# A change to a kernel

A Trainium2 kernel in raw Bass. Each change is traced through the code before it is run; then its result is given, and at the end why.

## The inputs

From the reference program:

~~~python
D_MODEL = 1024
BATCH = 1
SEQ = 512
DEPTH = 1
CHUNK = 64
N_META = 16
PAD = CHUNK - N_META
A_KDIM = 128
A_HEADS = D_MODEL // A_KDIM
A_FDIM = A_HEADS * A_KDIM
A_WIDTH = D_MODEL // 2
A_VDIM = A_WIDTH // A_HEADS
POOL_WINDOWS = (2, 4, 8, 16)
B_GROUPS = 4
B_WIDTH = D_MODEL // 2
B_GDIM = B_WIDTH // B_GROUPS
N_BRANCH = 2
SPLITS = (A_FDIM, 2 * A_FDIM, 2 * A_FDIM + A_WIDTH, 2 * A_FDIM + 2 * A_WIDTH,
          2 * A_FDIM + 2 * A_WIDTH + B_WIDTH, 2 * A_FDIM + 2 * A_WIDTH + B_WIDTH + D_MODEL)
IN_COLS = 2 * A_FDIM + 2 * A_WIDTH + B_WIDTH + N_BRANCH * D_MODEL
D_FF = ((8 * D_MODEL // 3 + 127) // 128) * 128
CONV_W = 3
EPS = 1e-6
DEPTH_2 = 2
HEAD_DIM = 64
N_Q_HEADS = 12
N_KV_HEADS_A = 4
N_MEM_HEADS = 4
N_MEM = 256
MIX_WIDTH = (N_Q_HEADS + N_MEM_HEADS) * HEAD_DIM
W_IN_A = (N_Q_HEADS + 2 * N_KV_HEADS_A + N_MEM_HEADS) * HEAD_DIM
W_IN_B = (3 * N_Q_HEADS + N_MEM_HEADS) * HEAD_DIM
WINDOW = 128
BLOCK = 128
GRID_W = 64
NA_ROWS_MAX = 8
NA_COLS = 16
def setup_inputs(seed=0):
    out = dict(first_inputs(seed))
    for name, value in second_inputs(seed + 1).items():
        if name != "x":
            out[name + "_2"] = value
    return out
def setup_inputs(seed=0):
    import zlib
    import numpy as np
    out = dict(_drawn_inputs(seed))
    spreads = {}
    factors = {'b_f': 8.0,
     'head_norm_g': 2.733,
     'conv_b': 8.0,
     'norm_mix_2': 6.479,
     'norm_ffn_2': 2.726,
     'norm_mem_2': 8.0,
     'norm_final_2': 2.875,
     'sink_a_2': 4.831}
    for name, (base, spread) in spreads.items():
        noise = np.random.default_rng([zlib.crc32(name.encode()), seed]).standard_normal(out[name].shape)
        drawn = base * np.exp(spread * noise) if base else spread * noise
        out[name] = __import__('jax').numpy.asarray(drawn.astype(out[name].dtype))
    for name, factor in factors.items():
        out[name] = (out[name] * factor).astype(out[name].dtype)
    return out
~~~

## The kernel

This version passes the check below. Parts that the changes do not touch are left out, as marked.

~~~python
from contextlib import ExitStack
import concourse.bass as bass
from concourse import mybir
from concourse.alu_op_type import AluOpType as ALU
ACT = mybir.ActivationFunctionType
AX = mybir.AxisListType
F32 = mybir.dt.float32
F32R = mybir.dt.float32r
U8 = mybir.dt.uint8
P = 128
D = 1024
KD = D // P
# ... lines 13 to 30 left out
HD = 64
VS = HD + 1
QH = 12
KVA = 4
MH = 4
AH = QH + MH
# ... lines 37 to 43 left out
def columns():
    at, n = {}, 0
    for name, width in (("lb0", 8), ("lb1", 8), ("norm1", 8), ("b_f", 8), ("head_g", 4), ("pool_scale", 4),
                        ("norm2", 8), ("conv_w", 3 * FT), ("conv_b", FT), ("final_g", 8), ("mix_g", 16),
                        ("ffn_g", 16), ("mem_g", 8), ("out_g", 8), ("sink", QH)):
        at[name] = n
# ... lines 50 to 52 left out
def constant_columns():
    at, n = {}, 0
    for name, width in (("ident", P), ("ones", P), ("eps", 1), ("slopes", QH), ("pair_ones", P), ("restart", T1),
                        ("first_counts", 64)):
        at[name] = n
# ... lines 58 to 60 left out
def build(nc, t):
    pc, cc = columns(), constant_columns()
    ctx = ExitStack()
    with ctx:
# ... lines 65 to 67 left out
        def sb(at, name, shape, dt=F32):
            size = 1 if dt == U8 else 4
            for n in shape[1:]:
                size *= n
            x = nc.alloc_sbuf_tensor_at(name, shape, dt, offset=at[0])
            at[0] += (size + 31) // 32 * 32
            return x
# ... lines 75 to 93 left out
        at = [region]
# ... lines 95 to 102 left out
        at = [first_rows]
# ... lines 104 to 111 left out
        at = [scratch]
# ... lines 113 to 120 left out
        at = [scratch + 5 * 4 * T1]
# ... lines 122 to 124 left out
        at = [region + 2 * HEADS * 4 * T1]
        mix_hi = sb(at, "mix_hi", [P, KD, T1], F32R)
        mix_lo = sb(at, "mix_lo", [P, KD, T1], F32R)
        at = [region]
# ... lines 129 to 138 left out
        k_lo_unused = region + 4 * SEQ * (AH + QH + KVA)
        at = [k_lo_unused]
# ... lines 141 to 144 left out
        ur, vr = cv[0], cv[1]
        memory_end = at[0]
        assert at[0] <= scratch
        out_rows = sb([ffn_end], "out_rows", [P, CHUNKS, D])
        at = [scratch + 5 * 4 * T1]
        mk_hi = sb(at, "mk_hi", [P, MH, NMEM], F32R)
# ... lines 151 to 161 stand in the diff
        y_heads = sb([region], "y_heads", [P, AH, SEQ])
        k_hi = sb(at, "k_hi", [P, QH, SEQ], F32R)
        k_lo = sb(at, "k_lo", [P, QH, SEQ], F32R)
        v_tok = sb(at, "v_tok", [P, 4, QH * VS])
        assert at[0] <= scratch
        scaled_heads = [sb([scratch + i * 4 * 2 * T1], f"scaled_heads{i}", [P, 2, SEQ]) for i in range(2)]
# ... lines 168 to 174 left out
        at = [fixed[0] - 2 * 4 * KD * T1]
# ... lines 176 to 183 left out
        at = [scratch]
# ... lines 185 to 193 left out
        sc0 = sb(at, "sc0", [META, CONV - SEQ])
        st = sb(at, "st", [P, 4, VD])
        dec = sb(at, "dec", [P, 4])
        vh = sb(at, "vh", [P, CHUNKS, VD])
        vh0 = sb(at, "vh0", [META, VD])
        spare = sb(at, "spare", [P, 1])
# ... lines 200 to 205 stand in the diff
            return ps[i][:, :, 0:CONV // 2]
        def late(x):
            return x[:, QLO:T1]
        def two(x):
            return x.rearrange("p (b n) -> p b n", b=2)
        masks = all_masks[:, 0:LEVELS * P].rearrange("p (g l b) -> p g l b", g=2, l=LEVELS)
# ... lines 212 to 219 left out
        def halves(x, l):
            h = 2 ** l
            v = x[:, META:T1].rearrange("p (n s h) -> p n s h", s=2, h=h)
            return v[:, :, 0, :], v[:, :, 1, :], v[:, :, 0, h - 1:h].to_broadcast([P, SEQ // (2 * h), h])
        def first_left(x, l):
            h = 2 ** l
            v = x[:, META:KEYS].rearrange("p (n s h) -> p n s h", s=2, h=h)
            return v[:, :, 0, :], v[:, :, 0, h - 1:h].to_broadcast([P, P // h, h])
        def last_left(x, l):
            h = 2 ** l
            v = x[:, KEYS:T1].rearrange("p (c n s h) -> p c n s h", c=2, s=2, h=h)
            return v[:, :, ::-1, 0, ::-1], v[:, :, ::-1, 0, h - 1:h].to_broadcast([P, 2, P // (2 * h), h])
# ... lines 232 to 240 left out
        def last_keys():
            return chunked(kk[:, KEYS:], 2)[:, :, ::-1]
        def chunked(x, n):
            return x.rearrange("p (c t) -> p c t", c=n)
# ... lines 245 to 260 left out
        pools = stage("pool", "step", "ready", "sum", "free")
        mx = stage("mx", "clear", "ln", "scan", "sub", "exp", "mul_r", "mul_l", "k", "kd_sub", "kd_exp", "log_k", "less", "qe_exp",
                   "qe", "turn", "score_read", "kdt", "meta", "states", "vh", "o", "o_read")
        oas = stage("oa", "sq", "inv", "scaled", "z", "hi", "lo", "last_lo", "pin_lo", "sum")
# ... lines 265 to 270 left out
            def at(self, name, count):
                return self.sems[name], count + self.base[name]
# ... lines 273 to 280 left out
        n1 = stage("first", "clear", "sq", "sq_last", "inv", "root", "meta_z", "turned", "hi", "lo", "wide", "factor", "scaled",
                   "scaled_hi", "scaled_lo")
        RAW_HEADS = 3
        late_counts = {"z": 0, "z_hi": KD, "z_lo": KD, "sq": KD, "acc": KD + 1, "sum": 1, "root": 1, "inv": 6, "wide": 1,
# ... lines 285 to 296 left out
        att_counts = {"mk_hi": 1, "mk_lo": 1, "scaled": 10, "q_hi": 10, "q_lo": 10, "va": 1, "vd": 1, "v23": 1, "s": 4 * AH, "ls": 4 * AH, "neg": AH, "exp": 4 * AH, "t": 4 * AH,
                      "pa": 3 * AH, "pd": AH, "y": AH, "sum": QH, "inv": AH, "out": AH, "bias": QH,
                      "turned": KD, "hi": KD, "lo": KD}
        ATT_START = {"s": 12, "ls": 12, "t": 12, "pa": 1, "pd": 1, "y": 2, "out": 3, "bias": 3}
        atts = rounds("att", att_counts, {**att_counts, "sum": 0, "scaled": 14, "q_hi": 14, "q_lo": 14, "va": 2, "vd": 2}, start=ATT_START)
        last = stage("last", "sq", "acc", "z", "turned", "rows", "add", "sum", "root", "inv", "out_dve", "out_pool", "out_act")
# ... lines 303 to 317 left out
        UNITS, WIDTHS = {}, []
# ... lines 319 to 343 left out
        TURNED = ((slice(0, 7 * HD), slice(HD, SEQ)), (slice(7 * HD, SEQ), slice(0, HD)))
# ... lines 345 to 364 left out
        def y_slot(head):
            return chunked(y_heads[:, head // 2 * 2, :], 4)[:, :, head % 2 * HD:(head % 2 + 1) * HD]
        def y_bank(r):
            return (ps[1][:, 0, :], ps[0][:, 1, :], ps[0][:, 0, :])[r][:, 0:4 * VS]
        def values_of(x, h0, heads):
            return x[:, h0 * VS:(h0 + heads) * VS].rearrange("p (h d) -> p h d", h=heads)[:, :, 0:HD]
        def by_head(x):
            return x.rearrange("p (h d) -> p h d", d=HD)
# ... lines 373 to 379 left out
        HALF_SEQ, DONE = SEQ // 2, (KD - 1) * P
# ... lines 381 to 384 left out
            return (ur, vr)[m % 2]
        def last_scale(c):
            return stat[:, 5, c:c + 1]
        def span(memory, b, l):
            return (0, NMEM) if memory or l else ((P, 2 * P), (0, 3 * P), (0, 3 * P), (0, 2 * P))[b]
        def key_block(memory, b, j, l):
# ... lines 391 to 398 stand in the diff
        def conv_outs(s):
            if s == 0:
                return [(ps[0][:, b, 0:CONV // 2], T1 - CONV + b * CONV // 2, CONV // 2) for b in range(2)]
            return [(ps[1][:, 0, 0:SEQ], META, SEQ)]
        def token_scale(l, c):
            return stat[:, (12, 5)[l], c:c + 1]
        def h_tile(tokens, k):
            return late(H[:, k, :]) if tokens == CONV else H[:, k, META:]
        def peeled(eng, count, body, this, after):
            if this == after:
                with eng.Fori(0, count) as i:
                    body(i, this)
            else:
                with eng.Fori(0, count - 1) as i:
# ... lines 413 to 423 left out
        def _(sp):
# ... lines 425 to 446 left out
            for first, c0 in ((0, 2 * D + 2 * WIDTH), (4, 2 * D + WIDTH)):
                with sp.Fori(0, 2) as i:
                    n = UNITS["pinog"] + first + 2 * i
# ... lines 450 to 479 left out
            def downs_and_memory():
                w_down = t["w_down"][0]
                for u, (kind, m) in enumerate(MERGED):
# ... lines 483 to 489 left out
                    else:
                        load(n, s, cols(w, MH * HD, 4, 4 * (m % 2), MH * HD), 4, MH * HD)
# ... lines 492 to 496 left out
            for l in range(2):
                w = (t["w_in_a_2"], t["w_in_b_2"])[l][0]
                qkw = (QH + (KVA, QH)[l]) * HD
                vw = (KVA, QH)[l] * HD
# ... lines 501 to 509 left out
                n, kt, width = UNITS[f"v{l}"], (4, 2)[l], (KVA * HD, 384)[l]
# ... lines 511 to 515 left out
                if l == 1:
                    with sp.Fori(0, QH // 3 - 1) as g:
# ... lines 518 to 529 left out
        def _(pool):
# ... lines 531 to 536 left out
            pool.wait_ge(n1["factor"], 2)
# ... lines 538 to 545 left out
            pool.memset(pin[:, :, 0:PADC], 0.0).then_inc(pools["step"], 1)
            pool.wait_ge(masks_ready, 1)
            pool.memset(pool_a[:, :], 0.0).then_inc(pools["step"], 1)
            pool.memset(pool_b[:, :], 0.0).then_inc(pools["step"], 1)
            steps = 3
            for g, w in enumerate(WINDOWS):
                pool.wait_ge(ps_free[g % 2], FREED["pinog"][g % 2] + 2 + g // 2)
                src, lag = pin[:, g, :], 1
                for r in range(g + 1):
                    dst = (pool_a, pool_b)[r % 2]
                    pool.wait_ge(pools["step"], steps)
                    pool.tensor_tensor(dst[:, lag:], src[:, lag:], src[:, 0:PADC + T1 - lag], ALU.add)\
                        .then_inc(pools["step"], 1)
                    steps += 1
                    src, lag = dst[:, :], 2 * lag
                pool.wait_ge(pools["step"], steps)
                c0 = cc["first_counts"] + 16 * g
                pool.tensor_tensor(src[:, PADC:PADC + 16], src[:, PADC:PADC + 16], con[:, c0:c0 + 16], ALU.mult)\
                    .then_inc(pools["step"], 1)
                pool.tensor_scalar(src[:, PADC + 16:], src[:, PADC + 16:], 1.0 / w, 1.0, ALU.mult, ALU.mult)\
                    .then_inc(pools["step"], 1)
                steps += 2
                pool.wait_ge(pools["step"], steps)
# ... lines 569 to 581 left out
            def low(src, hi, lo, done):
                pool.tensor_tensor(lo, src, hi.bitcast(F32), ALU.subtract).then_inc(done, 1)
# ... lines 584 to 600 left out
            for x, heads in ((v_tok, QH), (mv, MH)):
                for c in range(4):
                    pool.memset(x[:, c, :].rearrange("p (h d) -> p h d", h=heads)[:, :, HD:VS], 1.0)\
                        .then_inc(ones_set, 1)
            for l in range(2):
# ... lines 606 to 608 left out
                def biases(h, g, r):
                    if l == 0:
                        if h >= 3:
                            pool.wait_ge(*s.at("ls", 4 * h - 8))
                        pool.tensor_tensor(bias[l][r][:, 0:3 * P], att_con[:, 0:3 * P],
                                           con[:, bass.ds(cc["slopes"] + h, 1)].to_broadcast([P, 3 * P]),
                                           ALU.mult).then_inc(s["bias"], 1)
                    else:
                        pool.wait_ge(rpb_loaded[r], 16 * g + 16)
                        pool.wait_ge(*s.at("ls", 4 * h - 8))
                        for v in range(3):
                            mask = att_con[:, 3 * P + 4 * HB * v:3 * P + 4 * HB * (v + 1)]
                            x = pool.tensor_tensor(
                                blocked(bias[l][r][:, v * NMEM:(v + 1) * NMEM]), blocked(rpb_raw[r][:, :]),
                                mask.rearrange("p (n o c) -> p n o c", o=1, c=HB).to_broadcast([P, 4, GRID_R, HB]),
# ... lines 624 to 628 left out
                for h in range(2, QH):
# ... lines 630 to 632 left out
            for half in range(2):
                c = 2 * half + 1
                pool.wait_ge(last["inv"], 6 * half + 6)
                done = (DONE, 4 * P)[half]
                pool.tensor_scalar(out_rows[:, c, 0:done], out_rows[:, c, 0:done], last_scale(c), 1.0,
                                   ALU.mult, ALU.mult).then_inc(last["out_pool"], 1)
        @block.scalar
        def _(act):
# ... lines 641 to 683 left out
            act.activation(row_scale[:, 0:KEYS + P], ps[3][:, 0, 0:KEYS + P], ACT.Copy).then_inc(n1["factor"], 1)
            act.activation(row_scale[:, KEYS + P:], ps[3][:, 1, 0:P], ACT.Copy).then_inc(n1["factor"], 1)
# ... lines 686 to 732 left out
            def log_keys(h):
# ... lines 734 to 736 left out
                act.activation(chunked(B[:, KEYS:], 2), last_keys(), ACT.Ln, bias=tiny[:, :]).then_inc(mx["log_k"], 1)
# ... lines 738 to 740 left out
            act.activation(lbc[:, 2:4, :], lbc[:, 0:2, :], ACT.Exp).then_inc(lb_step, 1)
# ... lines 742 to 759 left out
            def expo(h, l):
                x = x_of(h, l)[:, :]
                act.wait_ge(mx["sub"], h * LEVELS + l + 1)
                act.activation(x, x, ACT.Exp).then_inc(mx["exp"], 1)
            def first_decays(h):
# ... lines 765 to 767 left out
                act.activation(kd[:, :], kd[:, :], ACT.Exp).then_inc(mx["kd_exp"], 1)
# ... lines 769 to 781 left out
            def head(h):
# ... lines 783 to 787 left out
                act.activation(qe[:, :], A[:, META:], ACT.Exp).then_inc(mx["qe_exp"], 1)
                act.activation(dec[:, 0:3], A[:, META + P - 1:META + 3 * P:P], ACT.Exp).then_inc(mx["qe_exp"], 1)
# ... lines 790 to 796 left out
                if h in POOL_HEADS:
                    g = POOL_HEADS.index(h)
                    act.wait_ge(pools["sum"], g + 1)
# ... lines 800 to 805 left out
                act.activation(kdt[:, 1:, :], chunked(ps[2][:, 1, P:], 3), ACT.Copy).then_inc(mx["kdt"], 1)
# ... lines 807 to 820 left out
            def taken(p):
                act.wait_ge(mx["o"], 2 * p + 3)
                for g in range(2):
                    for odd in range(2):
                        act.activation(chunked(qf[g * VD:(g + 1) * VD, 4 * p, META:], CHUNKS)[:, odd::2, :],
                                       chunked(ps[3][odd * VD:(odd + 1) * VD, 0, g * 2 * P:(g + 1) * 2 * P], 2),
# ... lines 827 to 831 left out
            def inverse(p, i):
                act.wait_ge(oas["sum"], p + 1)
# ... lines 834 to 836 left out
                act.activation(late(qf[:, 4 * p + 2, :]), late(qf[:, 4 * p + 2, :]), ACT.Exp, scale=-0.5).then_inc(oas["inv"], 1)
# ... lines 838 to 860 left out
            def residual_squares(name, tokens, sems, g=None, g2=None, order=None):
                n, freed = UNITS[name], FREED[name]
                def one(m, s, width):
                    if sems:
                        act.wait_ge(ps_free[s], freed[s] + 2 + m // 2)
                        hi, x, square = z_tile(z_hi, m, tokens), h_tile(tokens, m), sq[s][:, 0:tokens]
                        if order:
# ... lines 868 to 870 left out
                            for to, blocks in turned_blocks(z):
                                done = act.activation(to, x[:, blocks], ACT.Identity, scale=g(m))
                            done.then_inc(sems["z"], 1)
                            act.wait_ge(*sems.at("z", m + 1))
                            act.activation(hi, z, ACT.Copy).then_inc(sems["z_hi"], 1)
                            for to, blocks in turned_blocks(square):
                                done = act.activation(to, x[:, blocks], ACT.Square)
                            done.then_inc(sems["sq"], 1)
# ... lines 879 to 911 left out
            def merged_squares():
                n, freed, sums = UNITS["down_b"], FREED["down_b"], norm_a0
                for u, (kind, m) in enumerate(MERGED):
                    act.wait_ge(used, n + u + 3)
                    split_hi(n + u + 2, (n + u) % 2, WIDTHS[n + u + 2])
                    if kind == "down":
# ... lines 918 to 920 left out
                        act.activation(z_hi[:, m, 0:SEQ], x, ACT.Identity, scale=lbc[:, 4, m:m + 1])\
                           .then_inc(sums["z_hi"], 1)
                        if m >= 2:
                            act.wait_ge(*sums.at("acc", 2 * m))
                        act.activation(sq[i][:, 0:SEQ], x, ACT.Square).then_inc(sums["sq"], 1)
                        act.activation((ur, vr)[i][:, 0:SEQ], x, ACT.Square, scale=vec("final_g", m))\
                           .then_inc(sums["sq"], 1)
                    elif m % 4 < 2:
                        head = MH * (m // 4) + 2 * (m % 4)
                        for i in range(2):
                            for j in range(2):
                                x = act.activation(mk_raw[j * HD:(j + 1) * HD, head + i, :],
                                                   memory_bank(m)[i * HD:(i + 1) * HD, :], ACT.Copy)
                        x.then_inc(mem_keys, 1)
                    if m == 5 and kind == "mem":
                        late_root(sums, SEQ)
                    elif m == 6 and kind == "mem":
                        act.wait_ge(*sums.at("inv", 9))
                        act.activation(stat[:, 7, 0:4], stat[:, 6, 0:4], ACT.Sqrt).then_inc(sums["root"], 1)
# ... lines 940 to 979 left out
            def ffn(tag, tokens, s, norm, own, before=None, between=None, **scales):
                for b, half in enumerate("ab"):
# ... lines 982 to 985 left out
                    def body(j, width, first=False):
                        jj = b * FH + j
                        if first:
                            late_root(own, CONV if tag == "" else SEQ)
                        split_hi(n + 2 * j + 2, 0, width)
                        if first:
# ... lines 992 to 1018 left out
            def layer(l):
                n, freed = UNITS[f"qk{l}"], FREED[f"qk{l}"]
                queries, keys, s = 6, (2, 6)[l], atts[l]
                def rounded_heads(m):
                    act.wait_ge(*s.at("scaled", m + 1))
                    if m < queries or m >= queries + keys:
                        head = 2 * m if m < queries else 2 * (m - keys)
                        hi, tile = q_pair[0:HD, head:head + 2, :], scaled_heads[m % 2][0:HD, :, :]
                    else:
                        hi, tile = k_hi[:, 2 * (m - queries):2 * (m - queries) + 2, :], scaled_heads[m % 2][:, :, :]
                    if l and (m < queries or m >= queries + keys):
                        for to, of in TURNED:
                            done = act.activation(hi[:, :, to], tile[:, :, of], ACT.Copy)
                    else:
                        done = act.activation(hi, tile, ACT.Copy)
                    done.then_inc(s["q_hi"], 1)
                for m in range(queries + keys + 2):
# ... lines 1036 to 1049 left out
                    for j in range(2):
                        heads = ps[half][j * HD:(j + 1) * HD, 0:1, :]
                        if queries <= m < queries + keys:
                            for rows in (slice(0, HD), slice(HD, P)):
                                x = act.activation(scaled_heads[half][rows, j:j + 1, :], heads, ACT.Copy)
                        else:
                            x = act.activation(scaled_heads[half][0:HD, j:j + 1, :], heads, ACT.Copy, scale=HD ** -0.5)
# ... lines 1057 to 1062 left out
                def values_taken(half, count, width):
                    act.wait_ge(used, n + count * (half + 1) + 2)
                    for c in range(2):
                        x = act.activation(values_of(v_tok[:, c, :], half * width // HD, width // HD),
                                           by_head(v_bank(l, half, c)[:, 0:width]), ACT.Identity, scale=token_scale(l, c))
                    x.then_inc(atts[l]["va"], 1)
                def exps(h, r, memory, blocks):
                    for b in blocks:
                        lo, width = span(memory, b, l)
                        act.activation(ls(r, b)[:, lo:lo + width], ls(r, b)[:, lo:lo + width], ACT.Exp,
                                       bias=neg_max[r][:, b:b + 1])\
# ... lines 1074 to 1082 left out
                def step(h, r, n_, g):
                    mid, back = 1 <= n_ <= AH, 2 <= n_ < AH + 2
                    memory = n_ - 1 >= QH
                    if back:
                        copy(h - 2, n_ - 2 >= QH, 0)
                    if n_ == AH + 1:
                        turned_hi(0)
# ... lines 1090 to 1096 stand in the diff
                        if back:
                            copy(h - 2, n_ - 2 >= QH, b)
                        if n_ == AH + 1:
                            turned_hi(b)
                        if mid:
                            exps(h - 1, (r + 2) % 3, memory, ((1,), (2, 3))[b - 1])
                for half in range((1, 2)[l]):
                    count, width = ((2, KVA * HD), (4, 384))[l]
                    final = half == (0, 1)[l]
                    for i in range(count):
                        m = count * half + i
                        if i == count - 1:
                            if final:
                                step(1, 1, 1, 0)
# ... lines 1111 to 1113 left out
                head_steps(act, step, 2)
# ... lines 1115 to 1125 left out
        def _(dve):
# ... lines 1127 to 1140 left out
                dve.tensor_tensor(yy, y, y, ALU.mult).then_inc(n1["inv"], 1)
                dve.wait_ge(n1["inv"], 3)
                dve.tensor_tensor(f, yy, v, ALU.mult).then_inc(n1["inv"], 1)
                dve.wait_ge(n1["inv"], 4)
                dve.tensor_scalar(f, f, -0.5, 1.5, ALU.mult, ALU.add).then_inc(n1["inv"], 1)
                dve.wait_ge(n1["inv"], 5)
                dve.tensor_tensor(better, y, f, ALU.mult).then_inc(n1["inv"], 1)
# ... lines 1148 to 1150 left out
            dve.tensor_tensor(z_meta[:, :, :], H[:, :, 0:META],
                              par[:, pc["norm1"]:pc["norm1"] + KD].rearrange("p (k o) -> p k o", o=1)
                                 .to_broadcast([P, KD, META]), ALU.mult).then_inc(n1["meta_z"], 1)
# ... lines 1154 to 1167 left out
            dve.tensor_scalar(stat[:, 0, 0:5], stat[:, 6, 0:5], 1.0 / D, EPS, ALU.mult, ALU.add).then_inc(n1["inv"], 1)
# ... lines 1169 to 1178 left out
            def norm_inverse(s, tokens):
                n, width = pieces(tokens)
                v, root, y, yy, f, better = (stat[0:width, i, 0:n] for i in range(6))
                dve.wait_ge(*s.at("sum", 1))
                dve.tensor_scalar(v, ps[2][0:width, 0, 0:n], 1.0 / D, EPS, ALU.mult, ALU.add).then_inc(s["inv"], 1)
# ... lines 1184 to 1186 left out
                dve.tensor_tensor(yy, y, y, ALU.mult).then_inc(s["inv"], 1)
                dve.wait_ge(*s.at("inv", 3))
                dve.tensor_tensor(f, yy, v, ALU.mult).then_inc(s["inv"], 1)
                dve.wait_ge(*s.at("inv", 4))
                dve.tensor_scalar(f, f, -0.5, 1.5, ALU.mult, ALU.add).then_inc(s["inv"], 1)
                dve.wait_ge(*s.at("inv", 5))
                dve.tensor_tensor(better, y, f, ALU.mult).then_inc(s["inv"], 1)
                dve.wait_ge(*s.at("wide", 1))
            def late_mean(s, tokens):
                n, width = pieces(tokens)
                dve.wait_ge(*s.at("sum", 1))
                dve.tensor_scalar(stat[0:width, 0, 0:n], ps[2][0:width, 0, 0:n], 1.0 / D, EPS, ALU.mult, ALU.add)\
                   .then_inc(s["inv"], 1)
            def late_inverse(s, tokens, row=0, done=1, roots=1):
# ... lines 1201 to 1204 left out
                dve.wait_ge(*s.at("inv", done + 1))
                dve.tensor_tensor(yy, y, y, ALU.mult).then_inc(s["inv"], 1)
                dve.wait_ge(*s.at("inv", done + 2))
                dve.tensor_tensor(f, yy, v, ALU.mult).then_inc(s["inv"], 1)
                dve.wait_ge(*s.at("inv", done + 3))
                dve.tensor_scalar(f, f, -0.5, 1.5, ALU.mult, ALU.add).then_inc(s["inv"], 1)
                dve.wait_ge(*s.at("inv", done + 4))
                dve.tensor_tensor(better, y, f, ALU.mult).then_inc(s["inv"], 1)
            n = UNITS["qf"]
            dve.wait_ge(n1["factor"], 2)
# ... lines 1215 to 1243 left out
            def keys(h):
# ... lines 1245 to 1249 left out
                dve.tensor_scalar(last_keys(), chunked(qf[:, 2 * h + 1, KEYS:], 2), lbc[:, 2, h:h + 1],
# ... lines 1251 to 1297 left out
            def key_decays():
                last_two = A[:, META - 2:META].rearrange("p (g o) -> p g o", o=1)[:, ::-1]
                dve.tensor_tensor(chunked(kd[:, 0:2 * META], 2), last_two.to_broadcast([P, 2, META]),
                                  chunked(B[:, 0:META], 1).to_broadcast([P, 2, META]), ALU.add).then_inc(mx["kd_sub"], 1)
                ends = chunked(A[:, META:KEYS], 2)[:, :, P - 1:P].to_broadcast([P, 2, P])
                dve.tensor_tensor(chunked(kd[:, 2 * META:META + KEYS], 2), ends, chunked(B[:, META:KEYS], 2), ALU.add)
                dve.tensor_tensor(kd[:, META + KEYS:], A[:, KEYS + P - 1:KEYS + P].to_broadcast([P, P]),
# ... lines 1305 to 1330 left out
            def head(h):
# ... lines 1332 to 1336 left out
                def take(h, l):
# ... lines 1338 to 1343 left out
                    dve.copy_predicated(taken, mask.to_broadcast([P, 2, 2, P // (2 * w), w]),
# ... lines 1345 to 1443 left out
            def residual(name, tokens, sems, g=None, twice=False, order_in=None, order_out=None):
# ... lines 1445 to 1457 left out
                def square(sums, x, done):
                    dve.wait_ge(*sems.at("sq", done + 1))
                    dve.wait_ge(*sems.at("acc", done + 1 + twice))
# ... lines 1461 to 1501 left out
            def merged_residual():
# ... lines 1503 to 1507 left out
                    dve.tensor_tensor(stat[:, 11, 0:4], stat[:, 5, 0:4], stat[:, 5, 0:4], ALU.mult).then_inc(s["inv"], 1)
# ... lines 1509 to 1521 left out
                for u, (kind, m) in enumerate(MERGED):
# ... lines 1523 to 1527 left out
                    if kind == "down":
# ... lines 1529 to 1533 left out
                        for j, (total, x) in enumerate(((acc, sq[i]), (sig, (ur, vr)[i]))):
                            dve.wait_ge(*s.at("sq", 2 * m + j + 1))
                            dve.wait_ge(*s.at("acc", 2 * m + j + 1))
                            dve.tensor_tensor(total[:, 0:SEQ], total[:, 0:SEQ], x[:, 0:SEQ], ALU.add)\
# ... lines 1538 to 1548 left out
            def last_residual():
# ... lines 1550 to 1560 left out
                for half in range(2):
# ... lines 1562 to 1564 left out
                    dve.tensor_tensor(tile, tile, ps[1][:, half, 0:HALF_SEQ], ALU.add).then_inc(last["add"], 1)
# ... lines 1566 to 1570 left out
                    done = 6 * half
                    dve.wait_ge(last["sum"], half + 1)
                    dve.tensor_scalar(v.rearrange("p (b o) -> p b o", o=1), ps[0][:, :, half:half + 1], 1.0 / D, EPS, ALU.mult, ALU.add).then_inc(last["inv"], 1)
                    dve.wait_ge(last["root"], half + 1)
                    dve.reciprocal(y, root).then_inc(last["inv"], 1)
                    dve.wait_ge(last["inv"], done + 2)
                    dve.tensor_tensor(yy, y, y, ALU.mult).then_inc(last["inv"], 1)
                    dve.wait_ge(last["inv"], done + 3)
                    dve.tensor_tensor(f, yy, v, ALU.mult).then_inc(last["inv"], 1)
                    dve.wait_ge(last["inv"], done + 4)
                    dve.tensor_scalar(f, f, -0.5, 1.5, ALU.mult, ALU.add).then_inc(last["inv"], 1)
                    dve.wait_ge(last["inv"], done + 5)
                    dve.tensor_tensor(better, y, f, ALU.mult).then_inc(last["inv"], 1)
                    dve.wait_ge(last["inv"], done + 6)
# ... lines 1585 to 1587 left out
            def ffn(tag, tokens, s, norm, own, before=None, between=None, **scales):
                for b, half in enumerate("ab"):
# ... lines 1590 to 1593 left out
                    def body(j, width, first=False):
                        jj = b * FH + j
                        if first:
# ... lines 1597 to 1599 left out
                        if first:
# ... lines 1601 to 1657 left out
            def layer(l):
# ... lines 1659 to 1661 left out
                def scaled(m):
                    s_, pair = m % 2, m // 2
                    dve.wait_ge(ps_free[s_], freed[s_] + 2 + pair)
                    rows = P if first_key <= m < first_key + keys else HD
                    tiles = scaled_heads[s_][0:rows, :, :]
                    dve.tensor_tensor(tiles, tiles, att_scale[0:rows, 0:SEQ].rearrange("p (o n) -> p o n", o=1)
                                      .to_broadcast([rows, 2, SEQ]), ALU.mult).then_inc(s["scaled"], 1)
                def rest_heads(m):
                    dve.wait_ge(*s.at("q_hi", m + 1))
                    if m < first_key or m >= first_key + keys:
                        head = 2 * m if m < first_key else 2 * (m - keys)
                        tile, hi = scaled_heads[m % 2][0:HD, :, :], q_pair[0:HD, head:head + 2, :]
                        lo = q_pair[HD:, head:head + 2, :]
# ... lines 1675 to 1677 left out
                    if l and (m < first_key or m >= first_key + keys):
                        for to, of in TURNED:
                            done = dve.tensor_tensor(lo[:, :, to], tile[:, :, of], hi[:, :, to].bitcast(F32), ALU.subtract)
                    else:
                        done = dve.tensor_tensor(lo, tile, hi.bitcast(F32), ALU.subtract)
                    done.then_inc(s["q_lo"], 1)
# ... lines 1684 to 1706 left out
                def values_taken(half, count, width):
# ... lines 1708 to 1711 left out
                    for c in range(2, 4):
                        x = dve.tensor_scalar(values_of(v_tok[:, c, :], half * width // HD, width // HD),
# ... lines 1714 to 1718 left out
                def scored(h, b):
                    dve.wait_ge(*s.at("s", 4 * h + (b + 1)))
                def biased(h, r, b):
                    lo, width = span(False, b, l)
                    at_ = (0, NMEM, NMEM, 2 * NMEM)[b] if l else lo
                    dve.tensor_tensor_reduce(ls(r, b)[:, lo:lo + width], banks(r + b)[:, 0:width],
                                             bias[l][r][:, at_:at_ + width], 1.0, 3 * NEG, ALU.add, ALU.max,
                                             row_max[r][:, b:b + 1]).then_inc(s["ls"], 1)
                def largest(h, r, b):
                    def pairs_of(x):
                        return x.rearrange("p (j k) -> p j k", j=2)
                    dve.tensor_tensor_reduce(pairs_of(ls(r, b)[:, 0:NMEM]), pairs_of(banks(r + b)[:, 0:NMEM]),
                                             ones.rearrange("p (o k) -> p o k", o=1).to_broadcast([P, 2, P]),
                                             1.0, 3 * NEG, ALU.mult, ALU.max, row_max[r][:, b:b + 1])\
# ... lines 1733 to 1738 left out
                def negated(h, r):
                    if l == 0:
                        dve.scalar_tensor_tensor(neg_max[r][:, :], row_max[r][:, :], vec("sink", h), minus[:, :],
                                                 ALU.max, ALU.mult).then_inc(s["neg"], 1)
                    else:
                        dve.scalar_tensor_tensor(neg_max[r][:, :], row_max[r][:, :], -2.0, row_max[r][:, :],
                                                 ALU.mult, ALU.add).then_inc(s["neg"], 1)
                def front_blocks(h, blocks):
                    dve.wait_ge(*s.at("bias", h + 1))
                    dve.wait_ge(*s.at("q_lo", 2 * pairs))
                    for b in blocks:
                        scored(h, b)
                        biased(h, h, b)
                    if 3 in blocks:
                        dve.wait_ge(*s.at("ls", 4 * h + 4))
                        negated(h, h)
                def turned_lo(k):
                    dve.wait_ge(*s.at("hi", k + 1))
# ... lines 1757 to 1763 stand in the diff
                    if front:
                        dve.wait_ge(*s.at("t", 4 * h - 8))
                        if banded:
                            dve.wait_ge(*s.at("bias", h + 1))
                        scored(h, 0)
                    if front:
# ... lines 1770 to 1792 stand in the diff
                    if n_ == AH + 1:
                        turned_lo(0)
                    if back:
                        copy(h - 2, back_memory, 3)
                    if n_ == AH + 1:
                        turned_lo(1)
                        turned_lo(2)
                    if front:
                        summed(h, r, 3)
                        dve.wait_ge(*s.at("ls", 4 * h + 4))
                        if banded:
                            negated(h, r)
                        else:
                            dve.scalar_tensor_tensor(neg_max[r][:, :], row_max[r][:, :], -2.0, row_max[r][:, :],
                                                     ALU.mult, ALU.add).then_inc(s["neg"], 1)
                for half in range((1, 2)[l]):
                    count, width = ((2, KVA * HD), (4, 384))[l]
                    final = half == (0, 1)[l]
                    for i in range(count):
                        m = count * half + i
                        first = 8 * i // count
                        blocks = range(first % 4, first % 4 + 8 // count)
# ... lines 1815 to 1817 left out
                            front_blocks(1, blocks[len(blocks) // 2:])
                        elif final:
                            front_blocks(first // 4, blocks)
                        elif i == count - 1:
                            values_taken(half, count, width)
                        if not final or i < count - 1:
# ... lines 1824 to 1830 stand in the diff
                residual(f"out{l}", SEQ, norm_f[l], lambda k: vec("ffn_g", KD * l + k), order_in=l)
                if l == 0:
                    ffn("0", SEQ, ffn2[0], norm_a1, norm_f0, g=lambda k: vec("mix_g", KD + k), order_out=1)
                else:
                    ffn("1", SEQ, ffn2[1], None, norm_f1)
            layer(0)
            layer(1)
        @block.tensor
        def _(pe):
# ... lines 1840 to 1844 left out
            def products(s, k, w0, rhs_hi, rhs_lo, outs, first, last):
                rounded(s, k, w0, rhs_hi, rhs_lo, outs, first)
                return rest(s, k, w0, rhs_hi, outs, last)
            def rounded(s, k, w0, rhs_hi, rhs_lo, outs, first):
                for rhs, a in ((rhs_hi, first), (rhs_lo, False)):
# ... lines 1850 to 1861 left out
            def gemm(name, tokens, count, hi, lo, kt=KD, tile_ready=None, outs_of=None, after_unit=None, in_unit=None,
                     wide=0, first=0):
                n, freed = UNITS[name], FREED[name]
                def pair(i, tile_ready, outs_of=outs_of):
                    i = i + first
# ... lines 1867 to 1922 left out
            def norm_sum(s, tokens):
# ... lines 1924 to 1928 left out
                x.then_inc(s["sum"], 1)
            def norm_spread(s, tokens, row=5, done=6, bank=0):
                n, width = pieces(tokens)
                pe.wait_ge(*s.at("inv", done))
                for c in range(n):
                    b, lo = divmod(c * width, CONV // 2) if tokens == CONV else (bank, c * width)
                    x = pe.matmul(ps[3][:, b, lo:lo + width], stat[0:width, row, c:c + 1].to_broadcast([width, P]),
                                  ident[0:width, 0:width], start=True, stop=True)
                x.then_inc(s["wide"], 1)
            def factors():
# ... lines 1939 to 1941 left out
                pe.matmul(ps[3][:, 0, 0:META], first_scale(0, META).to_broadcast([META, P]), ident[0:META, 0:META],
                          start=True, stop=True)
                for c in range(CHUNKS):
                    b, lo = divmod(META + c * P, KEYS + P)
                    x = pe.matmul(ps[3][:, b, lo:lo + P], first_scale(c + 1).to_broadcast([P, P]), ident,
# ... lines 1947 to 1957 left out
            gemm("qf", T1, HEADS - RAW_HEADS, z_hi, z_lo, KD, lambda k: pe.wait_ge(n1["scaled_lo"], k + 1), qf_outs,
                 first=RAW_HEADS)
# ... lines 1960 to 2067 left out
            def pair_sum(p, i):
# ... lines 2069 to 2072 left out
                x.then_inc(oas["sum"], 1)
            def pooled(g):
# ... lines 2075 to 2078 left out
                x.then_inc(pools["sum"], 1)
# ... lines 2080 to 2171 left out
            def last_gemm(tile_ready):
# ... lines 2173 to 2181 left out
                def sums(half):
# ... lines 2183 to 2192 left out
                    y.then_inc(last["sum"], 1)
# ... lines 2194 to 2214 left out
                for half in range(2):
                    outs = [(ps[1][:, half, 0:HALF_SEQ], half * HALF_SEQ, HALF_SEQ)]
                    for k in range(FH):
# ... lines 2218 to 2220 left out
                        if half and k == 5:
                            sums(0)
# ... lines 2223 to 2226 left out
                sums(1)
                turn(KD - 1, 1, 2)
            def merged_gemm(tile_ready):
# ... lines 2230 to 2258 left out
                def values(u, m):
# ... lines 2260 to 2263 left out
                    for kk_ in range(4):
# ... lines 2265 to 2270 left out
                        if (m, kk_) == (6, 1):
                            pe.wait_ge(*norm_a0.at("acc", 2 * KD + 2))
                            for i, sums in enumerate((acc, sig)):
                                for c in range(4):
                                    y = pe.matmul(ps[2][:, 0, 4 * i + c:4 * i + c + 1], sums[:, c * P:(c + 1) * P],
                                                  ones[:, 0:1], start=True, stop=True)
                            y.then_inc(norm_a0["sum"], 1)
# ... lines 2278 to 2296 left out
            def layer(l):
# ... lines 2298 to 2309 left out
                count, kt, width = ((2, 4, KVA * HD), (4, 2, 384))[l]
                def scores(h, r, n_, b, kv):
                    memory = n_ >= QH
# ... lines 2313 to 2316 left out
                    head = n_ - QH if memory else kv
                    if l and not memory and b == 3:
                        bank = chunked(bank, 2)
                        hi, rest_ = (chunked(x[:, head, :], 4)[:, ::-3] for x in (hi, rest_))
                    else:
                        hi, rest_ = (x[:, head, lo:lo + width] for x in (hi, rest_))
                    pe.matmul(bank, q_pair[:, n_, b * P:(b + 1) * P], hi, start=True, stop=False)
                    pe.matmul(bank, q_pair[:, n_, b * P:(b + 1) * P], rest_, start=False, stop=True).then_inc(s["s"], 1)
                for half in range((1, 2)[l]):
# ... lines 2326 to 2330 left out
                    for i in range(count):
# ... lines 2332 to 2334 left out
                        scored = 0
                        for group in groups:
                            if group == (3,):
                                pe.wait_ge(ps_free[1], freed[1] + 1)
                            for kk_ in range(kt):
# ... lines 2340 to 2347 left out
                                if final and (not last_unit or kk_ % 2):
                                    h, block = divmod(kt * i + scored, 4)
                                    scored += 1
# ... lines 2351 to 2368 left out
                def values(h, r, memory, kv, n_):
# ... lines 2370 to 2372 left out
                    for b in range(4):
                        _, width = span(memory, b, l)
                        for j in range(width // P):
                            block = key_block(memory, b, j, l)
                            if memory:
                                v = mv[:, 2 * l + block, (n_ - QH) * VS:(n_ - QH + 1) * VS]
                            else:
                                v = v_tok[:, block, kv * VS:(kv + 1) * VS]
                            x = column_halves(y_bank(r)[:, b * VS:(b + 1) * VS], pts[h % 2][b][:, j * P:(j + 1) * P], v,
# ... lines 2382 to 2388 stand in the diff
                        x = pe.transpose(turn_bank(k)[:, c * P:(c + 1) * P],
                                         y_heads[:, 2 * k, c * P:(c + 1) * P], ident)
                    x.then_inc(s["turned"], 1)
                def step(h, r, n_, g):
                    front, back = n_ < AH, 2 <= n_ < AH + 2
                    kv, last_kv = (h, h - 3) if l else (g, g - 1)
                    rb, memory = (r + 1) % 3, n_ - 2 >= QH
                    if n_ == 2:
                        pe.wait_ge(*s.at("vd", (1, 2)[l]))
                    for b in range(4):
                        if front:
                            pe.wait_ge(*s.at("ls", 4 * h + (b - 2)))
                        if back:
                            turn(h - 2, rb, memory, b)
                        if front:
                            scores(h, r, n_, b, kv)
                        if b == 1 and n_ >= 3:
                            if n_ == 3:
                                pe.wait_ge(*s.at("va", (1, 2)[l]))
                            values(h - 3, r, n_ - 3 >= QH, last_kv, n_ - 3)
                        if n_ == AH + 1:
# ... lines 2410 to 2413 left out
                head_steps(pe, step, 2)
                for k in (4, 5, 6):
                    y_turn(k)
                pe.wait_ge(*s.at("out", AH - 1))
# ... lines 2418 to 2425 left out
def constants():
# ... lines 2427 to 2438 left out
    c[:, cc["slopes"]:cc["slopes"] + QH] = -2.0 ** (-8.0 * np.arange(1, QH + 1) / QH)
# ... lines 2440 to 2451 left out
def attention_constants():
# ... lines 2453 to 2457 left out
    for v, b in enumerate((0, 1, 3)):
        column = BC * b + q // HD * HB + q % HB
# ... lines 2460 to 2463 left out
def laid_out(inputs):
# ... lines 2465 to 2485 left out
    par[:, pc["sink"]:pc["sink"] + QH] = a["sink_a_2"][0][None]
# ... lines 2487 to 2494 left out
    across = key // HD * HB - HB + key % HB - (q // HD * HB + q % HB) + BC - 1
# ... lines 2496 to 2509 left out
~~~

## The check

Each version is built for the chip and then run in the instruction-level simulator with its race detector on. The run must end, and the outputs must be finite and agree with the reference within bounds. A version can fail by a data race, a semaphore race, a deadlock, NaN or inf, wrong values, a read of memory that it has not written, or a refusal by the build. The simulator fills memory that was never written with NaN and refuses most reads of bytes that still belong to an earlier tile.

## Change 1, to the kernel above

~~~diff
--- before.py
+++ after.py
@@ -151,11 +151,10 @@
         mk_lo = sb(at, "mk_lo", [P, MH, NMEM], F32R)
         mv = sb(at, "mv", [P, 2 * 2, MH * VS])
         att_con = sb(at, "att_con", [P, 3 * P + 3 * 4 * HB])
-        row_max = [sb(at, f"row_max{i}", [P, 4]) for i in range(3)]
         neg_max = [sb(at, f"neg_max{i}", [P, 4]) for i in range(3)]
-        row_sum = [sb(at, f"row_sum{i}", [P, 4]) for i in range(3)]
-        sink_exp = [sb(at, f"sink_exp{i}", [P, 4]) for i in range(3)]
-        rsum = [sb(at, f"rsum{i}", [P, 4]) for i in range(3)]
+        row_sum = sb(at, "row_sum", [P, 4])
+        sink_exp = [sb(at, f"sink_exp{i}", [P, 4]) for i in range(4)]
+        rsum = sb(at, "rsum", [P, 4])
         rpb_last = sb(at, "rpb_raw2", [P, NMEM])
         at = [region]
         q_pair = sb(at, "q_pair", [P, AH, SEQ], F32R)
@@ -200,6 +199,7 @@
         pool_w = sb(at, "pool_w", [P, 4, P])
         B = sb(at, "B", [P, T1])
         ps = [ctx.enter_context(nc.psum_tensor(f"ps{i}", [P, 2, 512], F32)) for i in range(4)]
+        row_max = [ps[1][:, 0, 500 + 4 * i:504 + 4 * i] for i in range(3)]
         def out528(i):
             return ps[i][:, :, 0:HALF]
         def out516(i):
@@ -391,8 +391,8 @@
             if memory:
                 return j
             return (b + j) % 4 if l else max(b - 1, 0) + j
-        def head_steps(eng, step, first=0):
-            for h in range(first, AH + 3):
+        def head_steps(eng, step, first=0, steps=AH + 3):
+            for h in range(first, steps):
                 step(h, h % 3, h, h // 3)
         def pieces(tokens):
             return (6, CONV // 6) if tokens == CONV else (4, P)
@@ -1090,7 +1090,7 @@
                     if mid:
                         act.wait_ge(*s.at("neg", h))
                         if l == 0 and not memory:
-                            act.activation(sink_exp[(r + 2) % 3][:, :], neg_max[(r + 2) % 3][:, :], ACT.Exp,
+                            act.activation(sink_exp[(h - 1) % 4][:, :], neg_max[(r + 2) % 3][:, :], ACT.Exp,
                                            bias=vec("sink", h - 1))
                         exps(h - 1, (r + 2) % 3, memory, (0,))
                     for b in (1, 2):
@@ -1757,7 +1757,7 @@
                     dve.tensor_tensor(mix_lo[:, k, 0:SEQ], turn_bank(k), mix_hi[:, k, 0:SEQ].bitcast(F32),
                                       ALU.subtract).then_inc(s["lo"], 1)
                 def step(h, r, n_, g):
-                    banded, front, back, done = n_ < QH, n_ < AH, 2 <= n_ < AH + 2, n_ >= 3
+                    banded, front, back, done = n_ < QH, n_ < AH, 2 <= n_ < AH + 2, n_ >= 4
                     back_memory = n_ - 2 >= QH
                     rb = (r + 1) % 3
                     summed = biased if banded else largest
@@ -1770,23 +1770,23 @@
                         summed(h, r, 0)
                         scored(h, 1)
                         summed(h, r, 1)
-                        scored(h, 2)
                     if done:
-                        y = chunked(y_bank(r), 4)
-                        sums, total = y[:, :, HD:VS], row_sum[r][:, :].rearrange("p (c o) -> p c o", o=1)
-                        factor = rsum[r][:, :].rearrange("p (c o) -> p c o", o=1)
-                        dve.wait_ge(*s.at("y", h - 2))
-                        if l == 0 and n_ - 3 < QH:
-                            dve.tensor_tensor(total, sums, sink_exp[r][:, :].rearrange("p (c o) -> p c o", o=1), ALU.add)\
+                        y = chunked(y_bank((r + 2) % 3), 4)
+                        sums, total = y[:, :, HD:VS], row_sum[:, :].rearrange("p (c o) -> p c o", o=1)
+                        factor = rsum[:, :].rearrange("p (c o) -> p c o", o=1)
+                        dve.wait_ge(*s.at("y", h - 3))
+                        if l == 0 and n_ - 4 < QH:
+                            dve.tensor_tensor(total, sums, sink_exp[h % 4][:, :].rearrange("p (c o) -> p c o", o=1), ALU.add)\
                                .then_inc(s["sum"], 1)
-                            dve.wait_ge(*s.at("sum", h - 2))
+                            dve.wait_ge(*s.at("sum", h - 3))
                             dve.reciprocal(factor, total).then_inc(s["inv"], 1)
                         else:
                             dve.reciprocal(factor, sums).then_inc(s["inv"], 1)
-                        dve.wait_ge(*s.at("inv", h - 2))
-                        dve.tensor_tensor(y_slot(h - 3), y[:, :, 0:HD], factor.to_broadcast([P, 4, HD]), ALU.mult)\
+                        dve.wait_ge(*s.at("inv", h - 3))
+                        dve.tensor_tensor(y_slot(h - 4), y[:, :, 0:HD], factor.to_broadcast([P, 4, HD]), ALU.mult)\
                            .then_inc(s["out"], 1)
                     if front:
+                        scored(h, 2)
                         dve.memset(carrier[:, :], 0.0)
                         summed(h, r, 2)
                         scored(h, 3)
@@ -1824,7 +1824,7 @@
                             split_lo(n + m + 2, i % 2, WIDTHS[n + m + 2])
                         if l and m == 0:
                             rest_heads(2 * pairs - 1)
-                head_steps(dve, step, 2)
+                head_steps(dve, step, 2, AH + 4)
                 for k in range(3, KD):
                     turned_lo(k)
                 split_lo(UNITS[f"out{l}"] + 1, 1)
@@ -2382,7 +2382,7 @@
                                               j == 0, j == width // P - 1)
                     x.then_inc(s["y"], 1)
                 def y_turn(k):
-                    pe.wait_ge(*s.at("out", 2 * k + 2))
+                    pe.wait_ge(*s.at("out", 14 if k == 3 else 2 * k + 2))
                     if k >= 6:
                         pe.wait_ge(*s.at("lo", k - 5))
                     for c in range(4):
~~~

### Trace

1. The diff, hunk by hunk.
 - Allocation: `row_max` leaves SBUF. `row_sum` and `rsum` go from three copies to one, and `sink_exp` from three to four.
 - PSUM: `row_max = [ps[1][:, 0, 500 + 4 * i:504 + 4 * i] for i in range(3)]`, columns 500 to 511 of bank 0 of `ps[1]`.
 - `head_steps` gains a `steps` bound.
 - ScalarE writes `sink_exp[(h - 1) % 4]`.
 - VectorE `step`: `done` is `n_ >= 4`, reads `y_bank((r + 2) % 3)`, waits on `y`, `sum` and `inv` at `h - 3`, writes `y_slot(h - 4)`. `scored(h, 2)` moves behind this block.
 - VectorE runs to `AH + 4`.
 - `y_turn(3)` waits for `out` 14 instead of 8.

2. SBUF space and extents. Each [P, 4] tile takes 32 bytes. Three `row_max`, two `row_sum` and two `rsum` go and one `sink_exp` comes, so use shrinks by 192 bytes. The last PSUM slice is 508:512, inside the 512 fp32 of one 2 KiB bank. Both fit.

3. Delayed `done`, counts. At `h = 4`, r = 1: `(r + 2) % 3 = 0`. Head 0's sums were written by `values(h - 3, r, ...)` at PE step 3, r = 0, into `y_bank(0)`, which matches. The wait `s.at("y", 1)` needs one increment: head 0's. Middle, h = 10: bank 0, y count 7, slot head 6; head 6 was written at PE step 9, r = 0. Last, h = 19 (range to `AH + 4` = 20): head 15, y count 16, total 16 increments. `front` and `back` are false at 19. The `sum` waits run 1 to 12 for heads 0 to 11, and QH is 12. The counts agree.

4. Can ScalarE overwrite `sink_exp` early? At ACT step h it writes index (h-1)%4 for head h-1. The previous holder is head h-5, read by VectorE at step h-1. ACT first waits `s.at("neg", h)`, incremented by the negation of head h-1 at VectorE step h-1, after that step's `done` block, whose `sum` and `inv` waits show the read complete. In VectorE step h, `sink_exp[h % 4]` holds head h-4. Closed by the `neg` wait.

5. Single `row_sum` and `rsum`. The reciprocal reads `row_sum` and increments `inv`; VectorE waits for that `inv` before going on, so the next step's sum cannot overtake the read. `rsum` is read by the multiply into `y_slot`, and rewritten a step later on the same queue, after several instructions and waits. For steps with `front`, the intervening waits on `s` and `ls` separate the two further. No fault shows.

6. Reuse of `y_bank`. Bank r is written at PE step h for head h-3 and read at VectorE step h+1; the next write is at PE step h+3. Values are issued after `pe.wait_ge(*s.at("ls", 4 * h + (b - 2)))`, at PE step h+3 with b = 1: 4(h+3) - 1. That count requires block 2 of step h+2, which VectorE issues after step h+1's `done`. For the tail, lines 2370 to 2372 are left out. No early overwrite is visible.

7. Can `y_turn(3)` deadlock on `out` 14? Head 13 is multiplied at VectorE step 17, before that step's `turned_lo(0)`. It needs `y` 14, from PE step 16. PE calls `y_turn` at step 17 or later, so neither waits on the other in a cycle on printed lines.

8. Who else uses bank 0 of `ps[1]` while `row_max` lives there? `y_bank` gives `(ps[1][:, 0, :], ps[0][:, 1, :], ps[0][:, 0, :])[r][:, 0:4 * VS]`. So r = 0 is columns 0:260 of the very bank. Bytes are disjoint from 500:512, and `start` clears status bits, not data. But the Trainium skill's PSUM page states that two engines on one bank and quadrant at once collide even at disjoint columns, including PE write against VectorE write.

9. Is there an order between them? Step 3, r = 0. PE: at b = 0 it waits `ls` 10 and issues `scores(3, 0)`; at b = 1 it waits `ls` 11, issues `scores(3, 1)`, then `values(0, 0, ...)` into `ps[1]` bank 0. VectorE: `scored(3, 0)` waits `s` 13, then `summed(3, 0, 0)` writes `row_max[0][:, 0:1]` in that bank; `scored(3, 1)` waits `s` 14, then `summed(3, 0, 1)` writes column 1. Those `s` increments come from scores issued before `values`. Hence nothing printed makes VectorE wait for `values(0)`, and PE's last `ls` wait is `ls` 11, which does not cover `ls` 13 and 14. The moved `scored(h, 2)` orders block 2 and what follows it, not blocks 0 and 1, since `scores(h, 2)` follows `values` on PE. Any waits in lines 2370 to 2372 would have to cover `ls` 14, while the natural one there is for transposed probabilities of head 0.

10. The other steps. At h = 6, 9, 12 and 15 the same pair meets again. At h = 4, r = 1, PE writes `ps[0]` bank 1, so `row_max[1]` in `ps[1]` bank 0 stands clear of that write. The collision is thus periodic, in both layers, in the overlap of a 4-block value product with the reductions around it, among them two that are released just before it.

11. Operand legality of `row_max` in PSUM. fp32 writes by VectorE are allowed. `biased` and `largest` have one PSUM stream, `banks(...)`, and one SBUF stream. `negated` with l = 0 reads `row_max` and SBUF `minus`: legal. But l = 1, and every memory head through the `else` branch, runs `scalar_tensor_tensor(neg_max[r], row_max[r], -2.0, row_max[r], ALU.mult, ALU.add)`: two tensor inputs, both now in PSUM. The skill's PSUM page allows at most one, and says the second is read as zeros with no error. Then the result would be -2 max instead of -max. Whether the builder refuses it, no printed line shows; if it does, the build stops before any race.

12. Weighing. Step 9's unordered bank sharing arises at head step 3 of layer 0, before any memory head reaches the two-PSUM negation at head 12. The illegal operand pair is the rival: a build check would meet it first, but none is shown. The forecast is a race on bank 0 of `ps[1]` between PE's `values` and VectorE's `row_max` write, with a build refusal next.

Verdict before the run: it fails with a data race (chance of passing: 14 in 100).

### Result

The version was refused by the build.

~~~text
AssertionError: scalar_tensor_tensor: in0 and in1 cannot both be in PSUM; an instruction reads at most one non-scalar input from PSUM (copy one to SBUF first)
  line 1836, in _: layer(0)
  line 1827, in layer: head_steps(dve, step, 2, AH + 4)
  line 396, in head_steps: step(h, h % 3, h, h // 3)
  line 1806, in step: dve.scalar_tensor_tensor(neg_max[r][:, :], row_max[r][:, :], -2.0, row_max[r][:, :],
~~~

## Trying a fix

Step 11 found it: at line 1806 both non-scalar inputs of `scalar_tensor_tensor` are `row_max[r]`, now PSUM. `negated` repeats this for layer 1. Negate through one-input `tensor_scalar`. Step 9's shared bank also needs ordering: `y` before block 0, `neg` before `values`.

~~~diff
--- before.py
+++ after.py
@@ -1742,6 +1742,6 @@
                                                  ALU.max, ALU.mult).then_inc(s["neg"], 1)
                     else:
-                        dve.scalar_tensor_tensor(neg_max[r][:, :], row_max[r][:, :], -2.0, row_max[r][:, :],
-                                                 ALU.mult, ALU.add).then_inc(s["neg"], 1)
+                        dve.tensor_scalar(neg_max[r][:, :], row_max[r][:, :], -1.0, 1.0,
+                                          ALU.mult, ALU.mult).then_inc(s["neg"], 1)
                 def front_blocks(h, blocks):
                     dve.wait_ge(*s.at("bias", h + 1))
@@ -1768,4 +1768,6 @@
                         scored(h, 0)
                     if front:
+                        if r == 0 and n_ >= 3:
+                            dve.wait_ge(*s.at("y", h - 2))
                         summed(h, r, 0)
                         scored(h, 1)
@@ -1804,6 +1806,6 @@
                             negated(h, r)
                         else:
-                            dve.scalar_tensor_tensor(neg_max[r][:, :], row_max[r][:, :], -2.0, row_max[r][:, :],
-                                                     ALU.mult, ALU.add).then_inc(s["neg"], 1)
+                            dve.tensor_scalar(neg_max[r][:, :], row_max[r][:, :], -1.0, 1.0,
+                                              ALU.mult, ALU.mult).then_inc(s["neg"], 1)
                 for half in range((1, 2)[l]):
                     count, width = ((2, KVA * HD), (4, 384))[l]
@@ -2406,4 +2408,6 @@
                             if n_ == 3:
                                 pe.wait_ge(*s.at("va", (1, 2)[l]))
+                            if front and r == 0:
+                                pe.wait_ge(*s.at("neg", h))
                             values(h - 3, r, n_ - 3 >= QH, last_kv, n_ - 3)
                         if n_ == AH + 1:
~~~

Both negations now read one PSUM tensor and give exactly minus the maximum. The added waits keep `values` in bank 0 of `ps[1]` apart from the reductions around it. At step 3 they need `neg` 3 and `y` 1, both reachable on printed lines. The risks are a cycle through left-out waits, another user of columns 500 to 511, or a fault in the delayed `done` block that the refusal hid. Chance of passing: 62 in 100.

The patched version failed with a data race.

~~~text
RaceCondition: Single-core race (core 0)
WRITE(rsum_121) without proper synchronization with prior op READ(rsum_121) which is DVE instruction #1132, but this WRITE is only synchronized with DVE instructions through #1131.
Prior Instruction I-5634 : DVE TensorTensor wait:S[att_inv]>=13 out=[dt.float32@y_heads_124_set+6144:[[8192, 128], [128, 4], [1, 64]]] in=[dt.float32@ps1_set:[[1024, 128], [65, 4], [1, 64]], dt.float32@rsum_121_set:[[4, 128], [1, 4], [0, 64]]] op=AluOpType.mult  update:S[att_out]++1
Current Instruction I-5639 : DVE Reciprocal wait:S[att_y]>=16 out=[dt.float32@rsum_121_set:[[4, 128], [1, 4]]] in=[dt.float32@ps0_set+576:[[1024, 128], [65, 4]]]  update:S[att_inv]++1
~~~

### A second try, on top of the first

The run shows the refusal gone and a fault it hid. `inv` 13 marks the prior multiply as head 12's, at VectorE step 16, reading the single `rsum`. The current reciprocal is head 13's, at step 17: its count `h - 3` is 14, and `ATT_START` likely adds 2 to make the message's 16. VectorE is known finished only through #1131, and the read is #1132. Up to step 15 the `front` waits on `ls` follow the multiply before the next reciprocal; from step 16 `front` is false, so steps 17, 18 and 19 lack any. Step 5 missed this. The change brought it by cutting `rsum` from three copies to one. A repair that keeps the single tile must show the previous multiply complete: `out` at `h - 4`, waited before the reciprocal.

~~~diff
--- before.py
+++ after.py
@@ -1778,4 +1778,6 @@
                         factor = rsum[:, :].rearrange("p (c o) -> p c o", o=1)
                         dve.wait_ge(*s.at("y", h - 3))
+                        if not front:
+                            dve.wait_ge(*s.at("out", h - 4))
                         if l == 0 and n_ - 4 < QH:
                             dve.tensor_tensor(total, sums, sink_exp[h % 4][:, :].rearrange("p (c o) -> p c o", o=1), ALU.add)\
~~~

At step 17 heads 0 to 12 have raised `out` 13 times, and `h - 4` is 13; steps 18 and 19 need 14 and 15. Each wait names multiplies already issued on VectorE, so it cannot deadlock. `row_sum` stays guarded by `inv`. The remaining risk is a further race in the tail or in the transposes on left-out lines, since the detector stops at the first one. Chance of passing: 77 in 100.

The patched version passed the check.

The run confirms that the last patch cures the `rsum` race and that no fault the check sees remains; it was not run on a chip. Untested alone are the `y` and `neg` waits on the shared bank, and the `out` waits of steps 16, 18 and 19; the one at 16 is more order than needed, since step 15's `ls` waits cover it. At steps 3, 6, 9, 12 and 15 `values` can no longer overlap the reductions. The `ATT_START` reading was a guess.

## Why change 1 failed

A VectorE instruction may take at most one tensor input from PSUM; the Trainium skill's PSUM page gives this limit, and the builder enforces it. While `row_max` lay in SBUF, naming it twice broke nothing.

The traceback runs through `layer(0)` and `head_steps`. Steps with `n_ < QH` call `negated`, whose `l == 0` form takes its second tensor, `minus[:, :]`, from outside `row_max`, and the build accepted it. The first step with `banded` false is h = 12, where `front` still holds because 12 < `AH` = 16, so the `else` branch is issued there.

The second fault's rule is that queue order on VectorE does not show an earlier read complete: a tile may be rewritten only after a wait or an explicit drain that covers its last read by an earlier instruction. Three copies of `rsum` protected this before. Reuse came three heads later, and the `inv` waits of the heads between, each on an instruction issued after the old read, covered it.

On a chip. The build refuses this version, so no program exists and nothing reaches a chip.

The trace in hindsight. Step 11 reached the cause, quoted the right instruction and cited the rule. It then left the outcome open with "Whether the builder refuses it, no printed line shows". The instruction breaks the limit just cited in plain sight, and a refusal counts as a failure, so a build refusal was the better forecast.

Step 12 ranked wrongly. It put the race first because it "arises at head step 3 of layer 0, before any memory head reaches the two-PSUM negation at head 12". That compares positions in a run, but every version is built before it is run. A refusal at step 12 of the build precedes a race at step 3 of the run.

Step 5 missed a race. It relied for `rsum` on "the same queue, after several instructions and waits" and checked only steps with `front`, not the tail that the change itself lengthened to `AH + 4`.

The bank sharing of steps 8 to 10 was never run without the added waits, so that it would have failed stays only likely; the patched version orders it. The 192 bytes of step 2 and the counts of steps 3, 6 and 7 recount correctly.

To carry over. When a buffer is moved from SBUF to PSUM, list every VectorE instruction that reads it and look for one that takes two tensor inputs from PSUM, the same buffer twice included. Rank a breach of that operand rule ahead of any race, because the build comes before the run. When copies of a tile are cut to one, find the wait that covers its last read in each step, the tail included.
